# A change to a kernel

A Trainium2 kernel in raw Bass. Each change is traced through the code before it is run; then its result is given, and at the end why.

## The inputs

From the reference program:

~~~python
D_MODEL = 1024
BATCH = 1
SEQ = 256
DEPTH = 2
CTX_LEN = 256
GRID_W = 64
N_MOD = 9
D_FF = 2816
EPS = 1e-6
A_HEADS = 4
A_HEAD_DIM = 128
A_WIDTH = A_HEADS * A_HEAD_DIM
MLSTM_CHUNK = 128
CONV_W = 3
B_GROUPS = 4
B_GROUP_DIM = 128
B_WIDTH = B_GROUPS * B_GROUP_DIM
SGU_CHUNK = 128
EVEN_IN = 4 * A_WIDTH + 4 * A_HEADS + 2 * B_WIDTH
EVEN_MIX = A_WIDTH + B_WIDTH
C_HEADS = 16
C_KV_HEADS = 4
C_GROUP = C_HEADS // C_KV_HEADS
C_HEAD_DIM = 64
WINDOW = 128
ATTN_BLOCK = 128
ODD_QKV = (C_HEADS + 2 * C_KV_HEADS) * C_HEAD_DIM
ROPE_BASE = 10000.0
N_EVEN = (DEPTH + 1) // 2
N_ODD = DEPTH // 2
f32 = jnp.float32
DEPTH_2 = 1
N_ATTN_HEADS = 16
QK_NOPE_DIM = 64
QK_ROPE_DIM = 32
V_HEAD_DIM = 64
Q_LORA_RANK = 384
KV_LORA_RANK = 256
ROPE_THETA = 10000.0
Q_BLOCK = 128
ATTN_SCALE = (QK_NOPE_DIM + QK_ROPE_DIM) ** -0.5
N_SSD_HEADS = 16
SSD_HEAD_DIM = 64
SSD_GROUPS = 2
HEADS_PER_GROUP = N_SSD_HEADS // SSD_GROUPS
SSD_STATE = 128
SSD_CONV = 5
SSD_CHUNK = 128
FFN_CONV = 3
def setup_inputs(seed=0):
    out = dict(first_inputs(seed))
    for name, value in second_inputs(seed + 1).items():
        if name != "x":
            out[name + "_2"] = value
    return out
def setup_inputs(seed=0):
    import zlib
    import numpy as np
    out = dict(_drawn_inputs(seed))
    spreads = {}
    factors = {'mlstm_norm': 8.0,
     'sgu_norm': 6.77,
     'sgu_b': 3.428,
     'attn_sink': 25.867,
     'q_norm_2': 8.0,
     'ssd_conv_b_2': 5.676,
     'ssd_d_2': 7.098,
     'ffn_conv_b_2': 8.0}
    for name, (base, spread) in spreads.items():
        noise = np.random.default_rng([zlib.crc32(name.encode()), seed]).standard_normal(out[name].shape)
        drawn = base * np.exp(spread * noise) if base else spread * noise
        out[name] = __import__('jax').numpy.asarray(drawn.astype(out[name].dtype))
    for name, factor in factors.items():
        out[name] = (out[name] * factor).astype(out[name].dtype)
    return out
~~~

## The kernel

This version passes the check below. Parts that the changes do not touch are left out, as marked.

~~~python
from contextlib import ExitStack
from itertools import count
import numpy as np
import concourse.bass as bass
from concourse import mybir
ALU = mybir.AluOpType
ACT = mybir.ActivationFunctionType
AX = mybir.AxisListType
F32 = mybir.dt.float32
F32R = mybir.dt.float32r
P = 128
D = 1024
KD = D // P
SEQ = 256
TOK = 2 * SEQ
TT = TOK // P
X_TILES = SEQ // P
EPS = 1e-6
F = 2816
# ... lines 20 to 22 left out
HEADS = 4
HEAD = 128
# ... lines 25 to 29 left out
C_DIM = 64
ROPE_BASE = 10000.0
GRID_W = 64
M_HEADS = 16
NOPE = 64
ROPE = 32
QD = NOPE + ROPE
V_DIM = 64
Q_RANK = 384
KV_RANK = 256
HEADS_AT_ONCE = 4
S_HEADS = 16
S_DIM = 64
# ... lines 43 to 48 left out
CHUNK = 2048
# ... lines 50 to 63 left out
def shape_constants():
# ... lines 65 to 69 left out
    turn = np.zeros((P, P), np.float32)
# ... lines 71 to 81 left out
    row = (np.arange(SEQ) // GRID_W).astype(np.float32)
    col = (np.arange(SEQ) % GRID_W).astype(np.float32)
# ... lines 84 to 91 left out
    axis = ROPE // 2
# ... lines 93 to 103 left out
class Line:
    def __init__(self, semaphore):
        self.semaphore, self.count, self.steps, self.passed = semaphore, 0, [], {}
    def wait(self, *marks):
        for m in marks:
# ... lines 109 to 113 left out
            if self.passed.get(id(m.semaphore), 0) < m.value:
                self.passed[id(m.semaphore)] = m.value
                self.steps.append((None, m.semaphore, m.value))
    def do(self, emit, *after, counted=True):
        self.wait(*after)
        if counted:
            self.count += 1
            self.steps.append((emit, self.semaphore, 1))
        else:
            self.steps.append((emit, None, 0))
        return Mark(self.semaphore, self.count)
    def load(self, out, in_, semaphore, value, *after):
        self.wait(*after)
        self.steps.append((lambda e: e.dma_start(out, in_), semaphore, 16))
        return Mark(semaphore, value)
    def last(self):
# ... lines 130 to 140 left out
        self.free = [(b, ()) for b in buffers]
    def take(self):
        return self.free.pop(0)
    def give(self, buffer, *last_use):
        self.free.append((buffer, last_use))
class Chunk:
    pass
class Program:
    def __init__(self, nc, dram, mem, sems, order):
        self.nc, self.dram, self.mem, self.sems = nc, dram, mem, sems
        self.PE, self.ACT, self.DVE, self.SP, self.POOL = (Line(sems[n]) for n in ("pe", "act", "dve", "sp", "pool"))
        self.banks = Buffers(mem["banks"])
        self.temps = Buffers(mem["temps"])
        self.columns = Buffers(mem["columns"])
# ... lines 155 to 157 left out
        self.chunks = {}
# ... lines 159 to 165 left out
    def tt(self, out, a, b, op, *after, line=None):
        return (line or self.DVE).do(lambda e: e.tensor_tensor(out, a, b, op), *after)
# ... lines 168 to 176 left out
    def act(self, out, in_, func, *after, **kw):
        return self.ACT.do(lambda e: e.activation(out, in_, func, **kw), *after)
    def mm(self, out, lhs, rhs, start, stop, *after, counted=False):
        return self.PE.do(lambda e: e.matmul(out, lhs, rhs, start=start, stop=stop, skip_group_check=True),
                          *after, counted=counted)
    def turn(self, out, in_, *after, counted=False):
        ident = self.mat("ident")[0:in_.shape[0], 0:in_.shape[0]]
        return self.PE.do(lambda e: e.transpose(out, in_, ident), *after, counted=counted)
# ... lines 185 to 188 left out
        return self.mm(out, wl, xh, False, stop, counted=counted)
# ... lines 190 to 192 left out
    def vec(self, name, i=0, n=1):
        at = VECTORS[name][0] + i
        return self.mem["vectors"][:, at:at + n]
    def mat(self, name):
        at = MATRICES.index(name) * P
# ... lines 198 to 220 left out
        name, at, width, parts = self.order[i]
# ... lines 222 to 230 left out
        c.ready = self.split(c.hi, c.lo, c.raw, c.landed, self.split_free[s])
        self.raw_free[slot] = c.ready
    def next_chunk(self, name, at, width, parts=True):
# ... lines 234 to 265 left out
        per = D // 256
        self.side += [(name, k, sec, q, pair, dest, bias, sections) for sec in sections for q in range(per)]
    def side_step(self, n=1):
        for _ in range(n):
            if not self.side:
                return
            name, k, sec, q, pair, dest, bias, _ = self.side.pop(0)
# ... lines 273 to 286 left out
    def end_side(self):
        if self.side_open is None:
            return
        row, ready, dest, bias, at = self.side_open
        self.side_open = None
        bank, free = self.banks.take()
# ... lines 293 to 306 left out
    def add_squares(self, bank, i, count, squares, *after):
        rows = slice(32 * (i % 4), 32 * (i % 4) + 32)
        return self.mm(bank[rows, 0:squares.shape[1]], self.mat("ones")[:, 0:32], squares, i < 4,
                       i + 4 >= count, *after, counted=True)
    def rstd(self, bank, count, n, width, *after):
        rows = 32 * min(count, 4)
        sums, free = self.temps.take()
        m = self.act(sums[0:rows, 0:n], bank[0:rows, 0:n], ACT.Copy, *after, free)
        self.banks.give(bank, m)
        total, free = self.banks.take()
        tiles = n // P
        for tt in range(tiles):
# ... lines 319 to 321 left out
        col, free = self.columns.take()
# ... lines 323 to 326 left out
        wide, free = self.banks.take()
# ... lines 328 to 330 left out
    def spread(self, bank, columns, tiles, *after):
        for tt in range(tiles):
            m = self.mm(bank[:, tt * P:(tt + 1) * P], columns[:, tt:tt + 1].broadcast_to((P, P)),
                        self.mat("ident"), True, True, *after, counted=tt == tiles - 1)
        return m
    def norm_of(self, tiles, n, width, *after):
        bank, free = self.banks.take()
# ... lines 338 to 350 left out
        sq, free = self.temps.take()
# ... lines 352 to 370 left out
        ready, scaled = [], []
# ... lines 372 to 391 left out
    def project(self, name, at, ktiles, cols, n, sources, ready, finish, first=True, last=True,
                banks=None, tokens=False, col0=0):
        chunk = self.next_chunk(name, at, ktiles * cols)
        hi = chunk.hi.rearrange("p (k n) -> p k n", k=ktiles)
        lo = chunk.lo.rearrange("p (k n) -> p k n", k=ktiles)
        out = []
        for t in range(cols // P):
            bank, free = self.banks.take() if banks is None else banks[t]
            for k in range(ktiles):
                c = slice(t * P, (t + 1) * P)
                xh, xl = sources(k)
                m = self.mm3(bank[:, 0:n], (hi[:, k, c], lo[:, k, c]), (xh, xl), first and k == 0,
                             last and k == ktiles - 1, chunk.ready, free, ready[k] if ready else None,
                             counted=k == ktiles - 1)
            out.append((bank, m))
        self.done_with(chunk, m)
        if last:
            for t, (bank, m) in enumerate(out):
                finish(t, bank, m)
        return out
    def project_group(self, specs, n, sources, ready):
        opened = []
        for name, at, cols, finish in specs:
# ... lines 415 to 427 left out
        for _, _, banks, finish in opened:
            for t, (bank, m) in enumerate(banks):
                finish(t, bank, m)
    def project_tokens(self, name, at, ktiles, cols, tiles, sources, ready, finish, view=None):
        chunk = self.next_chunk(name, at, ktiles * cols) if view is None else view
        hi = chunk.hi.rearrange("p (k n) -> p k n", k=ktiles)
        lo = chunk.lo.rearrange("p (k n) -> p k n", k=ktiles)
        for pair in range(len(tiles) // 2):
            bank, free = self.banks.take()
            for j in range(2):
                tt = tiles[2 * pair + j]
                for k in range(ktiles):
                    xh, xl = sources(k, tt)
                    m = self.mm3(bank[:, j * cols:(j + 1) * cols], (xh, xl), (hi[:, k, :], lo[:, k, :]), k == 0,
                                 k == ktiles - 1, chunk.ready, free, ready[k] if ready else None,
                                 counted=k == ktiles - 1)
            if pair == len(tiles) // 2 - 1:
                self.done_with(chunk, m)
            finish(pair, bank, m)
    def n_parts(self, k, n=TOK):
        return self.mem["n_hi"][:, k, 0:n], self.mem["n_lo"][:, k, 0:n]
    def add_gated(self, bank, m, k, gate, n, final=True):
# ... lines 450 to 458 left out
        ready = self.norm(self.mod_scale(dest, secs[1]), self.mod_scale(dest, secs[0]), n)
# ... lines 460 to 462 left out
        t, free = self.temps.take()
# ... lines 464 to 468 left out
    def hidden(self, w_in, w_out, n, ready, gate, finish):
# ... lines 470 to 484 left out
        def outward(half):
# ... lines 486 to 498 left out
            for j in tiles:
                self.a_free[placed[j][0]] = self.PE.last()
# ... lines 501 to 503 left out
        self.project_group([(w_in[0], w_in[1] + j, 2 * P, lambda t, bank, m, j=j: found[j].__setitem__(t, (bank, m)))
# ... lines 505 to 513 left out
    def even_mixer(self, dest):
        mem = self.mem
        n = TOK
        self.barrier()
        ready = self.norm(self.mod_scale(dest, 4), self.mod_scale(dest, 3), n)
# ... lines 519 to 522 left out
        src = lambda k: self.n_parts(k)
        src_t = lambda k, tt: (mem["n_hi"][:, k, tt * P:(tt + 1) * P], mem["n_lo"][:, k, tt * P:(tt + 1) * P])
        def conv(base, out):
            def finish(t, bank, m):
# ... lines 527 to 530 left out
                w = lambda tap: self.vec("conv", tap * 8 + tile)
                m = self.act(x[:, :], bank[:, :], ACT.Copy, m, free, scale=w(1))
                m = self.stt(xv[:, :, 1:SEQ], bv[:, :, 0:SEQ - 1], w(0), xv[:, :, 1:SEQ], ALU.mult, ALU.add, m)
                m = self.stt(xv[:, :, 0:SEQ - 1], bv[:, :, 1:SEQ], w(2), xv[:, :, 0:SEQ - 1], ALU.mult, ALU.add, m)
                self.banks.give(bank, m)
                m = self.act(out[:, tile % 4, :], x[:, :], ACT.Silu, m)
                self.temps.give(x, m)
            return finish
        small = mem["small"]
        gates = small[:, 0:TT * 16].rearrange("p (t g) -> p t g", t=TT)
        gate_marks, u_marks, vb_marks = [], [], []
        def store_u(t, bank, m):
# ... lines 543 to 553 stand in the diff
                             bank[:, :].rearrange("p (t n) -> p t n", t=2), ACT.Gelu_apprx_tanh, m)
                self.banks.give(bank, m)
                vb_marks.append(m)
# ... lines 557 to 563 stand in the diff
            self.project("even_in", c, KD, 256, n, src, ready, conv(2 * c, q_t))
        gv = gates.rearrange("p t (d w h) -> p t d w h", d=2, w=2)
        lf, e1, c_col, tmp = (small[:, i:i + 8 * TT].rearrange("p (t d h) -> p t d h", t=TT, d=2)
                              for i in (96, 128, 160, 192))
        m = self.log_one_plus_exp(lf, e1, gv[:, :, :, 1, :], -1.0, gate_marks, tmp)
        m_lf = self.ts(lf, lf, -1.0, None, ALU.mult, None, m)
        ss = small[:, 64:64 + TT]
        for tt in range(TT):
# ... lines 572 to 574 left out
        m = self.act(ss, ss, ACT.Sqrt, m, scale=1.0 / W_B, bias=mem["eps"][:, 0:1])
        m = self.DVE.do(lambda e: e.reciprocal(ss, ss), m)
        for tt in range(TT):
            m_vb = self.ts(vb[:, tt, :], vb[:, tt, :], ss[:, tt:tt + 1], None, ALU.mult, None, m)
        for c in range(2, 4):
            self.project("even_in", c, KD, 256, n, src, ready, conv(2 * c, k_t))
        bank, free = self.banks.take()
        bv = bank[:, 0:8 * TT].rearrange("p (t d h) -> p t d h", t=TT, d=2)
        for tt in range(TT):
            for d in range(2):
                tri = self.mat(("tri_f", "tri_b")[d])
                m = self.mm(bv[:, tt, d, :], tri, lf[:, tt, d, :], True, True, m_lf, free,
# ... lines 587 to 590 left out
        for g in range(GROUPS_B):
            bank, free = self.banks.take()
            for tt in range(TT):
                m = self.mm(bank[:, tt * P:(tt + 1) * P], vb[:, tt, g * P:(g + 1) * P], ws_t[:, g, :], True, True,
                            m_vb, tables, free, counted=tt == TT - 1)
            t, free = self.temps.take()
            m = self.stt(t[:, :].rearrange("p (t c) -> p t c", t=TT), bank[:, :].rearrange("p (t c) -> p t c", t=TT),
                         self.vec("sgu", g), sb[:, g, :].unsqueeze(1).broadcast_to((P, TT, P)), ALU.mult, ALU.add,
# ... lines 599 to 602 left out
            b_marks.append(m)
        for c in range(2):
            def store_v(pair, bank, m, c=c):
                m = self.act(v[:, 2 * pair:2 * pair + 2, c * 256:(c + 1) * 256],
                             bank[:, :].rearrange("p (t n) -> p t n", t=2), ACT.Copy, m)
# ... lines 608 to 613 left out
        n_used = self.PE.last()
# ... lines 615 to 618 left out
        ready = self.head_norms(mem["e_vb"], o_t)
        for c in range(4):
            self.project("even_out", c, KD, 256, n, src, ready,
                         lambda t, bank, mk, c=c: self.add_gated(bank, mk, 2 * c + t, self.mod_scale(dest, 5), n))
        self.barrier()
    def head_norms(self, h_sum, o_t):
        mem = self.mem
        m_in = self.DVE.last()
        sum_bank, free = self.banks.take()
        for h in range(HEADS):
            sq, sq_free = self.temps.take()
            m = self.act(sq[:, :], h_sum[:, h, :], ACT.Square, sq_free, m_in)
            m_sum = self.mm(sum_bank[32 * h:32 * h + 32, :], self.mat("ones")[:, 0:32], sq[:, :], True, True, m, free,
                            counted=True)
            self.temps.give(sq, m_sum)
        sums, free = self.temps.take()
        m = self.act(sums[:, :], sum_bank[:, :], ACT.Copy, m_sum, free)
        self.banks.give(sum_bank, m)
        cols, free = self.banks.take()
        pick = self.mat("ident").rearrange("p (h x) -> p h x", h=HEADS)[:, :, 0]
        for tt in range(TT):
            m_col = self.mm(cols[:, 4 * tt:4 * tt + 4], sums[:, tt * P:(tt + 1) * P], pick, True, True, m, free,
                            counted=tt == TT - 1)
        self.temps.give(sums, m_col)
        inv = mem["small"][:, 96:96 + TT * HEADS].rearrange("p (t h) -> p t h", t=TT)
        m = self.act(inv, cols[:, 0:TT * HEADS].rearrange("p (t h) -> p t h", t=TT), ACT.Sqrt, m_col,
                     scale=1.0 / HEAD, bias=mem["eps"][:, 0:1])
        self.banks.give(cols, m)
        m_inv = self.DVE.do(lambda e: e.reciprocal(inv, inv), m)
        ready = []
        for h in range(HEADS):
            bank, free = self.banks.take()
            m = self.spread(bank, inv[:, :, h], TT, m_inv, free)
            t, free = self.temps.take()
            m = self.tt(t[:, :], bank[:, :], h_sum[:, h, :], ALU.mult, m, free)
            self.banks.give(bank, m)
            m = self.stt(t[:, :], t[:, :], self.vec("mnorm", h), o_t[:, h, :], ALU.mult, ALU.mult, m)
            m = self.split(mem["n_hi"][:, h, :], mem["n_lo"][:, h, :], t[:, :], m, m_in)
# ... lines 657 to 662 stand in the diff
        m = self.act(e1, e1, ACT.Exp, m)
        m = self.ts(tmp, e1, 1.0, None, ALU.add, None, m)
        ln = self.act(out, tmp, ACT.Ln, m)
        m = self.stt(e1, tmp, 1.0, e1, ALU.subtract, ALU.subtract, m)
        r = self.DVE.do(lambda e: e.reciprocal(tmp, tmp), m, ln)
        m = self.tt(e1, e1, tmp, ALU.mult, r)
        m = self.tt(out, out, e1, ALU.subtract, m, ln)
        m = self.ts(tmp, x, sign, 0.0, ALU.mult, ALU.max, m)
        return self.tt(out, out, tmp, ALU.add, m)
    def mlstm(self, q_t, k_t, v, lf, c_col, m_cols):
        mem, small = self.mem, self.mem["small"]
        h_sum = mem["e_vb"]
        scale = HEAD ** -0.5
        order = ([2, 3, 0, 1], [3, 2, 1, 0])
        state = [mem["e_c0"], mem["e_c1"]]
        n_state = [small[:, 200 + 4 * d:204 + 4 * d] for d in range(2)]
        m_state = [[small[:, 208 + 4 * (2 * d + i):212 + 4 * (2 * d + i)] for i in range(2)] for d in range(2)]
        wide = lambda ap: ap.rearrange("p (h t) -> p h t", h=HEADS)
        ones, ident = self.mat("ones"), self.mat("ident")
        tiles = Buffers(mem["e_tiles"])
# ... lines 683 to 686 left out
        m_ready = [self.DVE.do(lambda e, d=d: e.memset(m_state[d][0], 0.0), m_cols) for d in range(2)]
        s_ready = [None, None]
# ... lines 689 to 691 left out
        def each_head(emit):
            for h in range(HEADS):
                m = emit(h, slice(h * P, (h + 1) * P), h == HEADS - 1)
            return m
        def item(d, step):
            tt = order[d][step]
            cols = slice(tt * P, (tt + 1) * P)
            tri, mask = self.mat(("tri_f", "tri_b")[d]), self.mat(("mask_f", "mask_b")[d])
            end = P - 1 if d == 0 else 0
            m_prev, m_next = m_state[d][step % 2], m_state[d][(step + 1) % 2]
            more = step < TT - 1
            b_bank, free = self.banks.take()
            each_head(lambda h, at, last: self.mm(b_bank[:, at], lf[:, tt, d, h:h + 1].broadcast_to((P, P)), tri,
                                                  True, True, free, m_cols))
            c_bank, free = self.banks.take()
            mc = each_head(lambda h, at, last: self.mm(c_bank[:, at], c_col[:, tt, d, h:h + 1].broadcast_to((P, P)),
                                                       ident, True, True, free, m_cols, counted=last))
            yield
            big_m, free = tiles.take()
            for h in range(HEADS):
                o, i = big_m[:, h * P:(h + 1) * P], c_bank[:, h * P:(h + 1) * P]
                if d == 1:
                    o, i = o[:, ::-1], i[:, ::-1]
                m_max = self.running_max(o, i, m_prev[:, h:h + 1], mc, free, m_ready[d])
            self.banks.give(c_bank, m_max)
            prev_ready = m_ready[d]
            m_end = wide(big_m[:, :])[:, :, end]
# ... lines 719 to 725 stand in the diff
                            ALU.subtract, m_max, free)
            w = small[:, 224 + 4 * (2 * d + step % 2):228 + 4 * (2 * d + step % 2)]
            m_w = self.tt(w, c_col[:, tt, d, :], m_end, ALU.subtract, m_max, w_used[d][step])
            s_bank, free = self.banks.take()
            m_s = each_head(lambda h, at, last: self.mm(s_bank[:, at], k_t[:, h, cols], q_t[:, h, cols], True, True,
                                                        free, counted=last))
            yield
            m_dec = each_head(lambda h, at, last: self.act(dec[:, at], dec[:, at], ACT.Exp, m_dec,
                                                           bias=c_col[:, tt, d, h:h + 1]))
            inter, free2 = tiles.take()
            m_int = each_head(lambda h, at, last: self.act(inter[:, at], big_m[:, at], ACT.Exp, m_max, free2,
# ... lines 737 to 743 stand in the diff
                m_k = each_head(lambda h, at, last: self.turn(kt_bank[:, at], k_t[:, h, cols], free3, counted=last))
            yield
            s, free4 = tiles.take()
            m_sc = self.stt(s[:, :], s_bank[:, :], scale, dec[:, :], ALU.mult, ALU.mult, m_s, m_dec, free4)
            self.banks.give(s_bank, m_sc)
            tiles.give(dec, m_sc)
            if step:
                qi, free5 = tiles.take()
                m_qi = self.tt(wide(qi[:, :]), q_t[:, :, cols], wide(inter[:, :]), ALU.mult, m_int, free5)
            if more:
                kw, free6 = tiles.take()
                m_w = self.ts(w, w, scale, None, ALU.mult, None, m_w)
                m_kw = self.tt(wide(kw[:, :]), wide(kt_bank[:, :]), w.unsqueeze(2).broadcast_to((P, HEADS, P)),
                               ALU.mult, m_k, m_w, free6)
                w_used[d][step + 2] = m_kw
                self.banks.give(kt_bank, m_kw)
            yield
            num, free7 = self.banks.take()
            den, free8 = self.banks.take()
            for h in range(HEADS):
                at = slice(h * P, (h + 1) * P)
# ... lines 765 to 782 stand in the diff
                    m_c = self.mm(n_loc[:, h:h + 1], kw[:, at], ones[:, 0:1], True, True,
                                  counted=h == HEADS - 1)
                tiles.give(kw, m_c)
                fade = wide(inter[:, :])[:, :, end]
                st = state[d]
                if step == 0:
                    m = self.copy(st[:, :, :], wide(c_loc[:, :]), m_c)
                    m = self.copy(n_state[d], n_loc[:, 0:HEADS], m_c)
                else:
                    m = self.tt(st[:, :, :], st[:, :, :], fade.unsqueeze(2).broadcast_to((P, HEADS, P)), ALU.mult,
                                m_d, m_int)
                    m2 = self.tt(n_state[d], n_state[d], fade, ALU.mult, m_d)
                    m = self.tt(st[:, :, :], st[:, :, :], wide(c_loc[:, :]), ALU.add, m, m_c)
                    m = self.tt(n_state[d], n_state[d], n_loc[:, 0:HEADS], ALU.add, m2)
                s_ready[d] = m
                self.banks.give(c_loc, m)
# ... lines 799 to 813 stand in the diff
            yield
            if h_first[tt]:
                m = self.tt(wide(r[:, :]), wide(r[:, :]), wide(num[:, :]), ALU.mult, m)
                m = self.tt(h_sum[:, :, cols], h_sum[:, :, cols], wide(r[:, :]), ALU.add, m, h_first[tt])
            else:
                m = self.tt(h_sum[:, :, cols], wide(r[:, :]), wide(num[:, :]), ALU.mult, m)
# ... lines 820 to 822 left out
        self.interleave([item(d, step) for step in range(TT) for d in range(2)], 2, 2)
        done = (self.PE.last(), self.ACT.last(), self.DVE.last())
        for tile, _ in lent:
            self.temps.give(tile, *done)
    def running_max(self, out, in_, start, *after):
        zeros = self.mem["zeros"][:, 0:1].broadcast_to((P, P))
        return self.DVE.do(lambda e: e.tensor_tensor_scan(out, zeros, in_, start, ALU.add, ALU.max), *after)
# ... lines 830 to 840 left out
    def rope(self, out, bank, m, rows, cos, sin, turn, *after):
        x, free = self.temps.take()
        m = self.act(x[0:rows, 0:SEQ], bank[0:rows, 0:SEQ], ACT.Copy, m, free)
        self.banks.give(bank, m)
        self.rope_from(out, x, m, rows, cos, sin, turn, *after)
    def rope_from(self, out, x, m, rows, cos, sin, turn, *after):
        bank, free = self.banks.take()
        m = self.mm(bank[0:rows, 0:SEQ], turn[0:rows, 0:rows], x[0:rows, 0:SEQ], True, True, m, free, counted=True)
        m = self.tt(x[0:rows, SEQ:TOK], bank[0:rows, 0:SEQ], sin[0:rows, :], ALU.mult, m, *after)
        self.banks.give(bank, m)
        m = self.tt(x[0:rows, 0:SEQ], x[0:rows, 0:SEQ], cos[0:rows, :], ALU.mult, m)
        m = self.tt(out, x[0:rows, 0:SEQ], x[0:rows, SEQ:TOK], ALU.add, m)
        self.temps.give(x, m)
        return m
    def softmax(self, bank, m, scale, sink, out, out_free, done):
        col, free = self.columns.take()
# ... lines 857 to 862 left out
        p, free = self.temps.take()
        m = self.act(p[:, :], bank[:, :], ACT.Exp, m, free, scale=scale, bias=top, accum_out=total)
        self.banks.give(bank, m)
        if sink is not None:
            m2 = self.act(col[:, 2:3], sink[0], ACT.Exp, bias=top)
# ... lines 868 to 874 left out
        t_bank, free = self.banks.take()
        for k in range(TT):
            m2 = self.turn(t_bank[:, k * P:(k + 1) * P], p[:, k * P:(k + 1) * P], m, free, counted=k == TT - 1)
# ... lines 878 to 881 left out
    def odd_mixer(self, dest):
        mem = self.mem
        self.barrier()
        ready = self.norm(self.mod_scale(dest, 4), self.mod_scale(dest, 3), TOK)
# ... lines 886 to 889 left out
        src_t = lambda k, tt: (mem["n_hi"][:, k, tt * P:(tt + 1) * P], mem["n_lo"][:, k, tt * P:(tt + 1) * P])
# ... lines 891 to 908 left out
        def head(kv, qb, j, shared):
            low = (kv % 2) * C_DIM
            rows = slice(low, low + C_DIM)
# ... lines 912 to 939 left out
            m = self.split(mem["n_hi"][rows, tiles, at], mem["n_lo"][rows, tiles, at],
                           t[rows, :].rearrange("p (j q) -> p j q", j=4), m, n_read)
            self.temps.give(t, m)
            out_ready.append(m)
# ... lines 944 to 950 left out
        for c in range(4):
            self.project("odd_out", c, KD, 256, SEQ, lambda k: self.n_parts(k, SEQ), [m] * KD,
                         lambda t, bank, mk, c=c: self.add_gated(bank, mk, 2 * c + t, self.mod_scale(dest, 5), SEQ))
        self.barrier()
    def second_mixer(self, dest):
        mem, small = self.mem, self.mem["small"]
        wsc = small[:, 0:2 * KD].rearrange("p (k s) -> p k s", k=KD)
        m = self.tt(wsc, dest[:, KD:2 * KD, :], self.vec("mix_pre", 0, KD).unsqueeze(2).broadcast_to((P, KD, 2)),
                    ALU.mult, self.DVE.last())
        self.barrier()
        ready = self.norm(lambda k, s: wsc[:, k, s:s + 1], self.mod_scale(dest, 0), TOK, m)
        tables = self.SP.load(mem["stage"][:, 0:2 * SEQ], self.dram["mla_tables"], self.sems["stage"], 48)
        cos, sin = mem["stage"][:, 0:SEQ], mem["stage"][:, SEQ:2 * SEQ]
        src = lambda k: self.n_parts(k)
        src_x = lambda k: self.n_parts(k, SEQ)
        src_t = lambda k, tt: (mem["n_hi"][:, k, tt * P:(tt + 1) * P], mem["n_lo"][:, k, tt * P:(tt + 1) * P])
        cq, ckv, kr = (mem["m_cqh"], mem["m_cql"]), (mem["m_ckh"], mem["m_ckl"]), mem["m_kr"]
        z_t, xs_t, b_t, c_t = mem["m_z"], mem["m_xs"], mem["m_b"], mem["m_c"]
        def latent(banks, n, weight, width, parts):
            inv, m = self.norm_of([b[:, 0:n] for b, _ in banks], n, width, [mk for _, mk in banks])
            for k, (bank, _) in enumerate(banks):
                t, free = self.temps.take()
                e = self.ts(t[:, 0:n], bank[:, 0:n], self.vec(weight, k), None, ALU.mult, None, free)
# ... lines 974 to 978 left out
            return e
        found = []
        for c in range(2):
            self.project("in_q", c, KD, (256, P)[c], SEQ, src_x, ready, lambda t, bank, m: found.append((bank, m)))
        m_cq = latent(found, SEQ, "q_norm", Q_RANK, cq)
# ... lines 984 to 996 stand in the diff
            return finish
        for c in range(4):
            self.project("in_z", c, KD, 256, SEQ, src_x, ready, store_z(c))
        def conv(base, n):
            def finish(t, bank, m):
# ... lines 1002 to 1006 left out
                w = lambda tap: self.vec("sconv_w", tap * 12 + tile)
                m = self.act(x[:, 0:n], bank[:, 0:n], ACT.Identity, m, free, scale=w(2),
                             bias=self.vec("sconv_b", tile))
                for tap in (0, 1, 3, 4):
                    off = tap - 2
                    o = slice(max(0, -off), SEQ - max(0, off))
                    i = slice(max(0, off), SEQ - max(0, -off))
                    m = self.stt(xv[:, :, o], bv[:, :, i], w(tap), xv[:, :, o], ALU.mult, ALU.add, m)
                self.banks.give(bank, m)
                out = xs_t[:, tile, 0:n] if tile < 8 else b_t[:, tile - 8, 0:n] if tile < 10 else c_t[:, tile - 10, :]
                m = self.act(out, x[:, 0:n], ACT.Silu, m)
                self.temps.give(x, m)
            return finish
# ... lines 1020 to 1031 stand in the diff
        self.latent_attention(cq, ckv, kr, cos, sin)
        self.barrier()
        mix = mem["m_mix"]
        parts = lambda k: (mem["y_hi"][:, k, :], mem["y_lo"][:, k, :])
        for q in range(4):
            banks = None
            for i in range(2):
                banks = self.project("mix_out", 2 * q + i, KD, 256, SEQ, lambda k, i=i: parts(8 * i + k), None,
                                     lambda t, bank, m, q=q: self.banks.give(
                                         bank, self.act(mix[:, 2 * q + t, :], bank[:, 0:SEQ], ACT.Copy, m)),
                                     first=i == 0, last=i == 1, banks=banks)
        self.post_norm(mix, dest, 2, "mix_post")
    def post_norm(self, mix, dest, sec, weight, last=False):
        small = self.mem["small"]
        gw = small[:, 0:KD]
        m0 = self.tt(gw, dest[:, sec * KD:(sec + 1) * KD, 0], self.vec(weight, 0, KD), ALU.mult, self.DVE.last())
        inv, m = self.norm_of([mix[:, k, :] for k in range(KD)], SEQ, D, self.ACT.last(), self.DVE.last())
        h = self.mem["h"]
        for k in range(KD):
            e = self.stt(mix[:, k, :], mix[:, k, :], gw[:, k:k + 1], inv[:, 0:SEQ], ALU.mult, ALU.mult, m, m0)
            self.h_ready[k] = self.tt(h[:, k, 0:SEQ], h[:, k, 0:SEQ], mix[:, k, :], ALU.add, e)
            if not last:
                self.add_square(k, SEQ)
        self.banks.give(inv, e)
    def ssd(self, dt):
        mem, small = self.mem, self.mem["small"]
        xs_t, b_t, c_t, z_t = mem["m_xs"], mem["m_b"], mem["m_c"], mem["m_z"]
        xs, bt, y, state, xd = mem["s_xs"], mem["s_b"], mem["s_y"], mem["s_state"], mem["s_xd"]
        cb = mem["s_cb"]
        at = 64 + 32 * TT
        da = small[:, at:at + 32 * TT].rearrange("p (t g) -> p t g", t=TT)
        col = small[:, at + 128:at + 256].rearrange("p (t g) -> p t g", t=TT)
        e1 = small[:, at + 256:at + 384].rearrange("p (t g) -> p t g", t=TT)
        neg_a = small[:, 0:32]
        m = self.log_one_plus_exp(da, e1, dt, 1.0, [], col)
        m = self.DVE.do(lambda e: e.tensor_copy(dt, da), m)
        m2 = self.act(neg_a, self.vec("a_log", 0, 32), ACT.Exp)
        m2 = self.ts(neg_a, neg_a, -1.0, None, ALU.mult, None, m2)
        m_da = self.tt(da, dt, neg_a.unsqueeze(1).broadcast_to((P, TT, 32)), ALU.mult, m, m2)
        bank, free = self.banks.take()
        for tt in range(TT):
            for d in range(2):
                g = slice(tt * 32 + d * 16, tt * 32 + d * 16 + 16)
# ... lines 1075 to 1078 left out
        for tt in range(TT):
# ... lines 1080 to 1091 left out
        bank, free = self.banks.take()
        for tt in range(X_TILES):
# ... lines 1094 to 1102 left out
        bank, free = self.banks.take()
# ... lines 1104 to 1112 left out
        spread = lambda ap, k: ap.rearrange("p (k h) -> p k h", k=k).unsqueeze(3).broadcast_to((P, k, 4, S_DIM))
# ... lines 1114 to 1122 left out
        def outputs(d, step, quad):
# ... lines 1124 to 1136 left out
            m2 = self.tt(wide(dec[:, :]), wide(a_bank[:, :]), mask.unsqueeze(1).broadcast_to((P, 4, P)), ALU.add, m,
                         free, m3)
            self.banks.give(a_bank, m2)
            for j in range(4):
                o, c = slice(j * P, (j + 1) * P), d * 16 + 4 * quad + j
                m2 = self.act(dec[:, o], dec[:, o], ACT.Exp, m2, m_col, bias=col[:, tt, c:c + 1])
# ... lines 1143 to 1145 left out
            m2 = self.tt(wide(dec[:, :]), wide(dec[:, :]), cbv[:, tt, g, :].unsqueeze(1).broadcast_to((P, 4, P)),
# ... lines 1147 to 1167 left out
        def update(d, step):
# ... lines 1169 to 1176 left out
            for g in range(S_GROUPS):
                bank, free = self.banks.take()
                m2 = self.mm(bank[:, :], bt[:, tt, g * P:(g + 1) * P], xd[d][:, 2 * g:2 * g + 2, :], True, True, m,
# ... lines 1180 to 1190 left out
        for step in range(TT):
# ... lines 1192 to 1209 left out
    def latent_attention(self, cq, ckv, kr, cos, sin):
        mem = self.mem
        buffers = Buffers(mem["l_p"])
        turn = self.mat("turn")
# ... lines 1214 to 1234 left out
        def keys(g, h):
# ... lines 1236 to 1247 left out
            m2 = self.copy(k_g[NOPE:QD, h, :], kr[NOPE:QD, :], group_free(g))
# ... lines 1249 to 1267 left out
        def head(g, h, qb):
# ... lines 1269 to 1276 left out
            rows = slice((h % 2) * V_DIM, (h % 2) * V_DIM + V_DIM)
# ... lines 1278 to 1304 left out
    def second_ffn(self, dest):
        mem, small = self.mem, self.mem["small"]
        wsc = small[:, 16:16 + KD]
        m = self.tt(wsc, dest[:, 4 * KD:5 * KD, 0], self.vec("ffn_pre", 0, KD), ALU.mult, self.DVE.last())
        ready = self.norm(lambda k, s: wsc[:, k:k + 1], self.mod_scale(dest, 3), SEQ, m)
        acc = mem["f_out"]
        def gate(j, n, g_bank, g_mark, u_bank, u_mark):
            t, free = self.temps.take()
            w = lambda tap: self.vec("fconv_w", tap * KF + j)
            m = self.act(t[:, 0:n], g_bank[:, 0:n], ACT.Identity, g_mark, free, scale=w(1),
                         bias=self.vec("fconv_b", j))
# ... lines 1316 to 1332 left out
    def compose(self):
# ... lines 1334 to 1340 left out
        self.DVE.wait(zero)
# ... lines 1342 to 1378 left out
        ctx_in = self.SP.load(h[:, :, SEQ:TOK], dram["ctx_2"], sems["h"], 32, self.barrier())
# ... lines 1380 to 1390 left out
    def ffn_with_gate(self, w_in, i, w_out, o, dest, secs, n):
        ready = self.norm(self.mod_scale(dest, secs[1]), self.mod_scale(dest, secs[0]), n)
        state = {"halved": False}
        def finish(k, bank, m, final):
            if not state["halved"]:
                state["halved"] = True
                self.section(dest, secs[2], ALU.mult, 0.5)
                self.DVE.wait(self.DVE.last())
# ... lines 1399 to 1471 left out
    mem["banks"] = [nc.alloc_psum_tensor(f"bank{i}", [P, 512], F32) for i in range(8)]
# ... lines 1473 to 1496 left out
def chunks(w, cols, width=None):
    kt, n = w.shape[0] // P, w.shape[1] // cols
    out = w.reshape(kt, P, n, cols).transpose(2, 1, 0, 3).reshape(n, P, kt * cols)
    if width and width > kt * cols:
        out = np.pad(out, ((0, 0), (0, 0), (0, width - kt * cols)))
    return out
def inward_chunks(w):
    g, u = w[:, :F].reshape(D, KF, P), w[:, F:].reshape(D, KF, P)
    return chunks(np.stack([g, u], axis=2).reshape(D, 2 * F), 2 * P)
def outward_chunks(w):
    out = []
    for half in range(2):
        rows = w[half * F // 2:(half + 1) * F // 2]
        for q in range(D // 256):
            part = rows[:, q * 256:(q + 1) * 256]
            out += [chunks(part[:6 * P], 256, 6 * 256), chunks(part[6 * P:], 256, 6 * 256)]
    return np.concatenate(out)
def features(v):
    return v.reshape(-1, P).T
def kernel(**inputs):
# ... lines 1517 to 1520 left out
    on_all = lambda v: np.broadcast_to(v.reshape(1, -1), (P, v.size))
    vectors = {
# ... lines 1523 to 1530 left out
        "c": np.concatenate([features(a[x]) for x in ("c", "c_ctx", "c_2", "c_ctx_2")], axis=1),
        "gate_b": on_all(a["mlstm_gate_b"]), "sink": on_all(a["attn_sink"]), "dt_b": on_all(a["ssd_dt_bias_2"]),
        "a_log": on_all(a["ssd_a_log_2"]),
    }
    vectors = np.concatenate([vectors[x] for x in VECTORS], axis=1)
    stream = lambda x: x[0].T.reshape(KD, P, SEQ).transpose(1, 0, 2)
    heads = [4 * kv + j for g in range(2) for j in range(4) for kv in (2 * g, 2 * g + 1)]
    qkv, q_cols = a["odd_w_qkv"][0], C_HEADS * C_DIM
    odd_q = qkv[:, :q_cols].reshape(D, C_HEADS, C_DIM)[:, heads].reshape(D, q_cols)
    odd_out = a["odd_w_out"][0].reshape(C_HEADS, C_DIM, D)[heads].reshape(q_cols, D)
    w_in, even = a["w_in_2"][0], a["even_w_in"][0]
# ... lines 1542 to 1548 stand in the diff
        "tokens": np.concatenate([stream(a["x"]), stream(a["ctx"])], axis=2), "ctx_2": stream(a["ctx_2"]),
        "even_tables": np.concatenate([a["sgu_ws"][0].transpose(2, 0, 1).reshape(P, 4 * P),
                                       on_all(a["sgu_b"])], axis=1),
        "ada": np.concatenate([chunks(w, 256) for w in a["ada_w"]]),
        "mod_2": chunks(a["w_mod_2"][0], 256),
# ... lines 1554 to 1567 stand in the diff
                            axis=1).reshape(8, P, CHUNK),
        "up": inward_chunks(a["w_up_2"][0]), "down": outward_chunks(a["w_down_2"][0]),
    }
    arrays = {k: np.ascontiguousarray(v) for k, v in arrays.items()}
    nc = bacc.Bacc("TRN2", target_bir_lowering=False, num_devices=1)
    dram = {k: nc.dram_tensor(k, v.shape, F32, kind="ExternalInput").ap() for k, v in arrays.items()}
# ... lines 1574 to 1576 left out
    return got.transpose(2, 1, 0).reshape(1, SEQ, D)
~~~

## The check

Each version is built for the chip and then run in the instruction-level simulator with its race detector on. The run must end, and the outputs must be finite and agree with the reference within bounds. A version can fail by a data race, a semaphore race, a deadlock, NaN or inf, wrong values, a read of memory that it has not written, or a refusal by the build. The simulator fills memory that was never written with NaN and refuses most reads of bytes that still belong to an earlier tile. The race detector takes semaphore waits and drains, with what follows from them, as order. Queue order serves between TensorE's matmuls and transposes, except in the row-tile case below; on another engine it does not order a compute instruction's write after an earlier compute instruction's read, whatever the distance. It also counts as data races, when nothing orders them, two engines on one PSUM bank and 32-partition quadrant, reads included; two matmuls from different row tiles of one tiling mode into one bank and quadrant; and two Pool instructions in which different Q7 cores both read or both write the same 16 partitions, the cores being counted from each operand's start partition. A wait on an engine's compute instruction covers its earlier compute instructions. Most reads of SBUF or PSUM bytes last written under another tensor's name are refused, padding included.

## Change 1, to the kernel above

~~~diff
--- before.py
+++ after.py
@@ -543,11 +543,8 @@
             m = self.act(u_t[:, t, :], bank[:, :], ACT.Gelu_apprx_tanh, m)
             self.banks.give(bank, m)
             u_marks.append(m)
-        def store_gates(pair, bank, m):
-            e = self.tt(gates[:, 2 * pair:2 * pair + 2, :], bank[:, 0:32].rearrange("p (t g) -> p t g", t=2),
-                        self.vec("gate_b", 0, 16).unsqueeze(1).broadcast_to((P, 2, 16)), ALU.add, m)
-            self.banks.give(bank, e)
-            gate_marks.append(e)
+        def store_gates(t, bank, m):
+            gate_marks.append(self.columns_of(bank, m, slice(0, 16), gates, "gate_b"))
         def store_vb(c):
             def finish(pair, bank, m):
                 m = self.act(vb[:, 2 * pair:2 * pair + 2, c * 256:(c + 1) * 256],
@@ -557,7 +554,7 @@
             return finish
         self.project_group([("even_in", 8 + c, 256, lambda t, bank, m, c=c: store_u(2 * c + t, bank, m))
                             for c in range(2)], n, src, ready)
-        self.project_tokens("even_gates", 0, KD, 16, range(TT), src_t, ready, store_gates)
+        self.project("even_gates", 0, KD, P, n, src, ready, store_gates)
         for c in range(2):
             self.project_tokens("even_in", 10 + c, KD, 256, range(TT), src_t, ready, store_vb(c))
         for c in range(2):
@@ -657,6 +654,20 @@
             self.temps.give(t, m)
             ready.append(m)
         return ready + [m] * (KD - HEADS)
+    def columns_of(self, bank, m, rows, out, bias):
+        n = rows.stop - rows.start
+        x, free = self.temps.take()
+        m = self.act(x[rows, :], bank[rows, :], ACT.Copy, m, free)
+        self.banks.give(bank, m)
+        turned, free = self.banks.take()
+        for tt in range(TT):
+            m2 = self.turn(turned[:, tt * n:(tt + 1) * n], x[rows, tt * P:(tt + 1) * P], m, free,
+                           counted=tt == TT - 1)
+        self.temps.give(x, m2)
+        m = self.tt(out, turned[:, 0:TT * n].rearrange("p (t g) -> p t g", t=TT),
+                    self.vec(bias, 0, n).unsqueeze(1).broadcast_to((P, TT, n)), ALU.add, m2)
+        self.banks.give(turned, m)
+        return m
     def log_one_plus_exp(self, out, e1, x, sign, after, tmp):
         m = self.ts(tmp, x, -1.0, None, ALU.mult, None, *after, self.DVE.last())
         m = self.tt(e1, tmp, x, ALU.min, m)
@@ -719,7 +730,10 @@
             m_ready[d] = self.tt(m_next, wide(b_bank[:, :])[:, :, end], m_end, ALU.add, m_max,
                                  m_prev_used[d][step])
             floor, free = tiles.take()
-            m_floor = self.tt(floor[:, :], b_bank[:, :], big_m[:, :], ALU.add, m_max, free)
+            for h in range(HEADS):
+                rows = slice(32 * h, 32 * h + 32)
+                m_floor = self.tt(floor[rows, 0:P], b_bank[rows, h * P:(h + 1) * P], big_m[rows, h * P:(h + 1) * P],
+                                  ALU.add, m_max, free)
             self.banks.give(b_bank, m_floor, m_ready[d])
             dec, free = tiles.take()
             m_dec = self.tt(wide(dec[:, :]), mask.unsqueeze(1).broadcast_to((P, HEADS, P)), wide(big_m[:, :]),
@@ -737,7 +751,7 @@
                                                            prev_ready, scale=-1.0, bias=m_prev[:, h:h + 1]))
             m_prev_used[d][step + 1] = m_int
             m_w = self.act(w, w, ACT.Exp, m_w)
-            m_floor = self.act(floor[0:1, :], floor[0:1, :], ACT.Exp, m_floor, scale=-1.0)
+            m_floor = self.act(floor[:, 0:P], floor[:, 0:P], ACT.Exp, m_floor, scale=-1.0)
             tiles.give(big_m, m_int, m_w)
             if more:
                 kt_bank, free3 = self.banks.take()
@@ -765,18 +779,19 @@
                 self.mm(num[:, at], v[:, tt, at], s[:, at], True, step == 0, free7, m_sc)
                 if step:
                     self.mm(num[:, at], state[d][:, h, :], qi[:, at], False, True, m_qi, s_ready[d])
-                m_d = self.mm(den[:, h:h + 1], s[:, at], ones[:, 0:1], True, step == 0, free8)
-                if step:
-                    m_d = self.mm(den[:, h:h + 1], qi[:, at], n_state[d][:, h:h + 1], False, True)
-                m_d = self.mm(den[:, 4 + h:5 + h], floor[0:1, at], ones[0:1, 0:1], True, True, m_floor,
-                              counted=h == HEADS - 1)
+            for h in range(HEADS):
+                m_d = self.mm(den[32 * h:32 * h + 32, 0:P], ones[:, 0:32], s[:, h * P:(h + 1) * P], True, step == 0,
+                              free8, counted=h == HEADS - 1)
+            if step:
+                for h in range(HEADS):
+                    m_d = self.mm(den[32 * h:32 * h + 32, 0:P], n_state[d][:, h:h + 1].broadcast_to((P, 32)),
+                                  qi[:, h * P:(h + 1) * P], False, True, counted=h == HEADS - 1)
             tiles.give(s, m_d)
-            tiles.give(floor, m_d)
             if step:
                 tiles.give(qi, m_d)
             if more:
                 c_loc, free9 = self.banks.take()
-                n_loc = den[:, 8:12]
+                n_loc = den[:, P:P + HEADS]
                 for h in range(HEADS):
                     at = slice(h * P, (h + 1) * P)
                     self.mm(c_loc[:, at], kw[:, at], v[:, tt, at], True, True, m_kw, free9)
@@ -799,15 +814,18 @@
                 tiles.give(inter, m)
             else:
                 tiles.give(inter, m_int, self.DVE.last())
-            col, free11 = self.columns.take()
-            m = self.act(col[:, 0:8], den[:, 0:8], ACT.Abs, [m_c, s_ready[d]] if more else m_d, free11)
-            self.banks.give(den, m, s_ready[d] if more else None)
-            m = self.tt(col[:, 0:4], col[:, 0:4], col[:, 4:8], ALU.max, m)
-            m = self.DVE.do(lambda e: e.reciprocal(col[:, 0:4], col[:, 0:4]), m)
+            rden, free11 = tiles.take()
+            m = self.act(rden[:, 0:P], den[:, 0:P], ACT.Abs, [m_c, s_ready[d]] if more else m_d, free11)
+            self.banks.give(den, m)
+            m = self.tt(rden[:, 0:P], rden[:, 0:P], floor[:, 0:P], ALU.max, m, m_floor)
+            tiles.give(floor, m)
+            m = self.DVE.do(lambda e: e.reciprocal(rden[:, 0:P], rden[:, 0:P]), m)
             yield
             r_bank, free12 = self.banks.take()
-            m = self.spread(r_bank, col, HEADS, m, free12)
-            self.columns.give(col, m)
+            m = each_head(lambda h, at, last: self.mm(r_bank[:, at], ones[32 * h:32 * h + 1, :],
+                                                      rden[32 * h:32 * h + 1, 0:P], True, True, m, free12,
+                                                      counted=last))
+            tiles.give(rden, m)
             r, free13 = tiles.take()
             m = self.act(r[:, :], r_bank[:, :], ACT.Copy, m, free13)
             self.banks.give(r_bank, m)
@@ -984,13 +1002,14 @@
         found = []
         self.project("in_kv", 0, KD, 256, TOK, src, ready, lambda t, bank, m: found.append((bank, m)))
         m_ckv = latent(found, TOK, "kv_norm", KV_RANK, ckv)
-        def store_kr(t, bank, m):
+        dt = small[:, 64:64 + 32 * TT].rearrange("p (t g) -> p t g", t=TT)
+        def store_dt_kr(t, bank, m):
             e = self.act(kr[:, :], bank[:, :], ACT.Copy, m)
-            self.banks.give(bank, e)
+            self.m_dt = self.columns_of(bank, e, slice(0, 2 * S_HEADS), dt, "dt_b")
             x, free = self.temps.take()
             e = self.act(x[0:QD, 0:SEQ], kr[0:QD, 0:SEQ], ACT.Copy, e, free)
             self.m_kr = self.rope_from(kr[0:QD, 0:SEQ], x, e, QD, cos, sin, self.mat("turn"), tables)
-        self.project("in_kr", 0, KD, P, TOK, src, ready, store_kr)
+        self.project("in_dt_kr", 0, KD, P, TOK, src, ready, store_dt_kr)
         def store_z(c):
             def finish(t, bank, m):
                 self.banks.give(bank, self.act(z_t[:, 2 * c + t, :], bank[:, 0:SEQ], ACT.Silu, m))
@@ -1020,12 +1039,6 @@
         for c in range(6):
             n = TOK if c < 5 else SEQ
             self.project("in_xbc", c, KD, 256, n, src if c < 5 else src_x, ready, conv(2 * c, n))
-        dt = small[:, 64:64 + 32 * TT].rearrange("p (t g) -> p t g", t=TT)
-        def store_dt(pair, bank, m):
-            e = self.tt(dt[:, 2 * pair:2 * pair + 2, :], bank[:, 0:64].rearrange("p (t g) -> p t g", t=2),
-                        self.vec("dt_b", 0, 32).unsqueeze(1).broadcast_to((P, 2, 32)), ALU.add, m)
-            self.banks.give(bank, e)
-        self.project_tokens("in_dt", 0, KD, 32, range(TT), src_t, ready, store_dt)
         self.barrier()
         self.ssd(dt)
         self.barrier()
@@ -1542,7 +1555,9 @@
     z_at = Q_RANK + KV_RANK + ROPE
     x_at = z_at + D_INNER
     dt_at = x_at + D_INNER + 2 * S_GROUPS * S_STATE
-    kr_at = Q_RANK + KV_RANK - NOPE
+    kr_at = Q_RANK + KV_RANK
+    dt_kr = np.concatenate([w_in[:, dt_at:], np.zeros((D, NOPE - 2 * S_HEADS), np.float32),
+                            w_in[:, kr_at:kr_at + ROPE], np.zeros((D, P - QD), np.float32)], axis=1)
     gates_at = 4 * W_A
     arrays = {
         "matrices": square, "vectors": vectors, "odd_tables": odd, "mla_tables": mla,
@@ -1554,14 +1569,13 @@
         "ffn_in": np.concatenate([inward_chunks(w) for w in a["ffn_w_in"].reshape(4, D, 2 * F)]),
         "ffn_out": np.concatenate([outward_chunks(w) for w in a["ffn_w_out"].reshape(4, F, D)]),
         "even_in": chunks(np.concatenate([even[:, :gates_at], even[:, gates_at + 16:]], axis=1), 256),
-        "even_gates": chunks(even[:, gates_at:gates_at + 16], 16),
+        "even_gates": chunks(np.pad(even[:, gates_at:gates_at + 16], ((0, 0), (0, P - 16))), P),
         "even_out": chunks(a["even_w_out"][0], 256),
         "odd_q": chunks(odd_q, 256), "odd_kv": chunks(qkv[:, q_cols:], 256), "odd_out": chunks(odd_out, 256),
         "in_q": np.concatenate([chunks(w_in[:, :256], 256), chunks(w_in[:, 256:Q_RANK], P, CHUNK)]),
         "in_kv": chunks(w_in[:, Q_RANK:Q_RANK + KV_RANK], 256),
-        "in_kr": chunks(w_in[:, kr_at:kr_at + P], P),
+        "in_dt_kr": chunks(dt_kr, P),
         "in_z": chunks(w_in[:, z_at:x_at], 256), "in_xbc": chunks(w_in[:, x_at:dt_at], 256),
-        "in_dt": chunks(w_in[:, dt_at:], 32),
         "q_up": chunks(a["w_q_up_2"][0], HEADS_AT_ONCE * QD),
         "kv_up": chunks(a["w_kv_up_2"][0], HEADS_AT_ONCE * P),
         "mix_out": np.stack([chunks(a["w_out_2"][0][i * D:(i + 1) * D], 256) for i in range(2)],
~~~

### Trace

1. Hunks in order.
 - `store_gates`: now calls `columns_of` on a feature-major bank, rows 0:16, and writes `gates` (`small[:, 0:64]`).
 - `even_gates`: goes through `project` with 128 columns and n=512 instead of `project_tokens`.
 - `columns_of`: new; one temp, one more bank, four transposes, one DVE add.
 - `floor`: four DVE adds, one per 32-row quadrant, into columns 0:128.
 - Exp of `floor`: on `[:, 0:P]` instead of row 0.
 - `den`: sums in four column tiles `[32h:32h+32, 0:128]`; `floor` is no longer multiplied in; `n_loc` moves to columns 128:132.
 - Tail: `rden` tile replaces `col`; `floor` is kept longer; `den` is given back on one mark; the spread becomes four matmuls with K=1 into `r_bank`.
 - `store_dt_kr`, the removed `in_dt`, and host arrays `dt_kr`, `even_gates` padded to 128 columns.

2. `columns_of` for gates. `self.act(x[rows, :], bank[rows, :], ACT.Copy, m, free)` writes x[0:16, 0:512]. The four transposes read x[0:16, 128tt:128tt+128] and write turned[:, 16tt:16tt+16], so 64 columns in all. `turn` slices the identity to 16x16. All four start at partition 0, so they sit on one row tile. The last is counted; the DVE add waits m2 and reads exactly turned[:, 0:64]. `gates` is (P, 4, 16), and the bias view is (P, 4, 16). The bank goes back on the ACT mark, x on m2, turned on the add. `gate_marks` holds one DVE mark that `log_one_plus_exp` receives. Closed.

3. Is the wider gate weight consistent? `project` asks for ktiles*cols = 8*128 = 1024 values; `chunks(np.pad(... P - 16), P)` gives width 1024. There is one t, so one finish call. Closed.

4. `dt_kr`: 32 dt columns, 64-32 = 32 zeros, 32 rope columns, 128-96 = 32 zeros: 128 wide. Rope values land in rows 64:96, which `keys` reads as `kr[NOPE:QD, :]`. Rows 0:32 of the bank hold dt for all 512 tokens; `columns_of` turns them into 4*32 = 128 columns, and `dt` is `small[:, 64:192]`. Is the bank released before the kr copy has read it? The kr copy is an earlier ACT instruction, and the release mark is the later ACT copy in `columns_of`, which covers it. `wsc` is small[:, 0:16], disjoint from dt. The barrier before `self.ssd(dt)` stays. Closed.

5. `floor`. The lhs of the b matmul is `lf[...].broadcast_to((P, P))`, so every partition of b_bank holds the same row; c_bank and hence big_m likewise. For h=0 rows 0:32 take columns 0:128; for h=3 rows 96:128 take columns 384:512. One input is PSUM, the other SBUF on the same rows. After four adds all 128 rows of floor[:, 0:128] are written, and the Exp waits the last, which covers the earlier three. b_bank goes back on m_floor and m_ready. big_m goes back on m_int and the ACT m_w; that ACT instruction waits the DVE m_w, issued after the floor adds. Closed.

6. `den` flags. For h=0..3 the first loop uses start=True on rows 32h:32h+32. The Trainium skill's PSUM page puts the clear at bank x written quadrants, so h=1's clear does not touch quadrant 0. The second loop adds with start False into the same quadrant. Values: ones^T s gives the sum over keys for each query, and n_state^T qi the state term; both are [32 equal rows, 128 queries]. These are K=128 matmuls on different column tiles of one row span, so they are not different row tiles. n_state is ready because the preceding num matmul waits `m_qi, s_ready[d]`. Then n_loc uses start=True on columns 128:132: it clears bits, not data, and the sums in 0:128 are finished. Closed.

7. Is `self.banks.give(den, m)` short of `s_ready[d]`? The Abs waits `[m_c, s_ready[d]] if more else m_d`, so the mark of the Abs follows the DVE read of n_loc. The dropped mark is implied. The WAR on n_state: the fade multiply waits m_d, which is counted at h=3 of the second loop. Closed.

8. Tiles. Held at four yields of one item: 3 (big_m, floor, dec), 3 (floor, dec, inter), 5 (floor, inter, s, qi, kw), then now 1 (rden) where it was 0. Inside the fourth part floor and rden stand together after s, qi, kw and inter have been given, so 2. The peak of 5 is unchanged, and an item in its tail adds one tile beside another whose seg-2 use is at most 4. That total of 5 is below the 5+3 already reached if the other item lags by two parts; the code of `interleave` is left out. No excess is shown.

9. `rden`. Abs writes [:, 0:128] from all four quadrants of den; max waits m and m_floor; floor is given on the max; the reciprocal is in place and waits m. Every byte read has been written. Closed.

10. The new spread: `self.mm(r_bank[:, at], ones[32 * h:32 * h + 1, :], rden[32 * h:32 * h + 1, 0:P], True, True, m, free12, counted=last)`. By hand:
 - h=0: operands start at partition 0, K=1, output r_bank[0:128, 0:128].
 - h=1: start 32, output r_bank[0:128, 128:256].
 - h=2: start 64, columns 256:384.
 - h=3: start 96, columns 384:512.
 Start partitions 0/32/64/96 are legal for these K=1 operands. M is 128, so each output spans all four quadrants. The bank is [P, 512] fp32, 2 KiB: one bank. Which row tile does each use? The Trainium skill's tensor engine page takes the row position from where the operands start in SBUF. With K=1 at 32 and at 96 only 32-row tiles fit, so at least h=1 and h=3 are different row tiles of one mode, and all four are if the others are also 32 rows.

11. Does anything order these four? Each waits the same reciprocal mark m and free12; `Line.wait` drops a wait already passed, so h=1..3 add none. Only h=3 increments. Queue order is what remains, and the check excludes it across row tiles. The Trainium skill's PSUM page states that matmuls from different row tiles of one tiling mode into one bank x quadrant collide. The removed code went through `self.spread`, whose operands all start at partition 0 with K=128: one row span. So the suspicion does not close: h=0..3 write bank r_bank in quadrants 0..3 from different row tiles, unordered.

12. Reader side: the ACT copy of r_bank waits the counted h=3 matmul; rden is given on the same mark. The values would be right in a serial run: row 32h of ones times rden's row 32h replicates 1/den of head h.

13. Weighing. Gates, dt, kr, floor and den close. The one fault is in the first item's tail, step 0 of d=0, and recurs in all eight items. It does not depend on the schedule, since no wait stands between the matmuls. The result expected is a data race report on the PSUM bank.

Verdict before the run: it fails with a data race (chance of passing: 6 in 100).

### Result

The version failed with a data race.

~~~text
PsumBankConflict: PSUM bank conflict (core 0): PE WRITE(bank1) and the earlier PE WRITE(bank1) both use PSUM bank 1, partitions 0-31, and nothing orders them: the earlier instruction is PE instruction #2975 and engine PE is only synchronized with PE instructions through #2968. PSUM collision: two Tensor Engine matmuls from different row tiles (stationary operands at SBUF partitions 0 and 32, tiling mode 32x128) write the same PSUM bank quadrant (partitions 0-127 and 0-127) without ordering. The PE array runs different row tiles of one tiling mode concurrently; on trn2 this is NRT error 1004 (PSUM_COLLISION) at 4 or more fp32 columns per matmul and silently wrong sums at 1-2 columns.
Prior Instruction I-4134 :  PE Matmult wait:S[s_act]>=266 out=[dt.float32@bank1_set:[[512, 128], [1, 128]]] in=[dt.float32@e_tile10_106_set:[[512, 1], [1, 128]], dt.float32@matrices_70_set+640:[[1152, 1], [1, 128]]] start_tensor_calc=True stop_tensor_calc=True tile_size=(32, 128) tile_position=(0, 0) 
Current Instruction I-4135 :  PE Matmult out=[dt.float32@bank1_set+128:[[512, 128], [1, 128]]] in=[dt.float32@e_tile10_106_set+16384:[[512, 1], [1, 128]], dt.float32@matrices_70_set+37504:[[1152, 1], [1, 128]]] start_tensor_calc=True stop_tensor_calc=True tile_size=(32, 128) tile_position=(32, 0) 
~~~

## Trying a fix

Steps 10 and 11 found this fault: I-4134 and I-4135 are the h=0 and h=1 spread matmuls into bank1, at tile positions (0, 0) and (32, 0). A repair must give all four one 128-row span; an `ident` column can select row 32h instead of slicing.

~~~diff
--- before.py
+++ after.py
@@ -823,6 +823,6 @@
             yield
             r_bank, free12 = self.banks.take()
-            m = each_head(lambda h, at, last: self.mm(r_bank[:, at], ones[32 * h:32 * h + 1, :],
-                                                      rden[32 * h:32 * h + 1, 0:P], True, True, m, free12,
+            m = each_head(lambda h, at, last: self.mm(r_bank[:, at], ident[:, 32 * h:32 * h + 1].broadcast_to((P, P)),
+                                                      rden[:, 0:P], True, True, m, free12,
                                                       counted=last))
             tiles.give(rden, m)
~~~

Column 32h of `ident` is one only at row 32h, so each product still copies that head's row to all partitions, now with K=128 and one row span, where queue order serves. All 128 rows of `rden` are written; a non-finite value in one head would now spread through 0 times it to the others, which is unlikely. The buffers and counts stay. The remaining risk is a fault later in the program, such as around `store_dt_kr`, hidden until now. Chance of passing: 86 in 100.

The patched version passed the check.

The run confirms that the patched spread passes the whole check, values included, so no later fault was hidden behind this one; no chip run was made. The patch cures the fault, since all four matmuls now use the same 128 rows. It gives up the separate row tiles and keeps the rest of the change. The try's "A repair must give all four one 128-row span" is stricter than the rule: a semaphore wait between the matmuls, or a PSUM bank for each row tile, would also remove the fault. No other printed matmul shows the slip.

## Why change 1 failed

The deciding rule is in the check's text: two matmuls from different row tiles of one tiling mode may not write one bank and quadrant unordered, even at disjoint columns. Before the change `spread` contracted all 128 partitions, so queue order was enough. The fault would also show on a chip: each matmul writes 128 columns, where error 1004 is raised from 4 up.

The trace in hindsight. Steps 10 and 11 decided it. Step 10 left the height of the tiles at starts 0 and 64 conditional ("if the others are also 32 rows"); the message settles start 0 as 32x128, while start 64 is not named.

Step 8 is false in "Inside the fourth part floor and rden stand together": four yields come before `rden` is taken, so it is the fifth part. The step's list of yields leaves out the first, at which no tile is held, and the last, at which `r` is held; its counts of tiles hold. Its comparison with "5+3 already reached" rested on the left-out `interleave`. The patched version takes and gives the same tiles and passes, which settles that doubt.

The patched version also keeps `columns_of`, the quadrant sums in `den` and the padded weights, and its pass agrees with the closures of steps 2 to 7 and 9.

To carry over. When a change slices matmul operands to a few rows at partitions 32h, work out the row tile of each matmul and check that different ones of one tiling mode never write the same PSUM bank and quadrant without a wait or an explicit drain between them, even at disjoint columns. Where all 128 rows are written and finite, contracting them with an identity column selects the same row without changing row tile.
